# A change to a kernel

A Trainium2 kernel in raw Bass. Each change is traced through the code before it is run; then its result is given, and at the end why.

## The inputs

From the reference program:

~~~python
D_MODEL = 1024
BATCH = 1
SEQ = 512
DEPTH = 2
GRID_W = 64
CTX_LEN = 256
N_MIXERS = 2
N_FNET_LAYERS = (DEPTH + 1) // 2
N_RWKV_LAYERS = DEPTH // 2
N_VRES_LAYERS = N_RWKV_LAYERS - 1
FNET_GROUPS = 4
FNET_GROUP_DIM = D_MODEL // FNET_GROUPS
HEAD_SIZE = 64
N_HEADS = D_MODEL // HEAD_SIZE
D_DECAY_LORA = 64
D_AAA_LORA = 64
D_MV_LORA = 32
D_GATE_LORA = 128
N_DIRS = 2
N_EXPERTS = 16
D_EXPERT = 1024
CAPACITY_FACTOR = 2
NORM_EPS = 1e-6
LNX_EPS = 64e-5
HEAD_DIM = 64
N_GROUP_HEADS = 4
GROUP_WIDTH = N_GROUP_HEADS * HEAD_DIM
MIX_WIDTH = 4 * GROUP_WIDTH
MLA_Q_RANK = 256
MLA_KV_RANK = 128
MLA_NOPE = 64
MLA_ROPE = 32
MLA_V = 64
SWA_KV_HEADS = 2
SWA_WINDOW = 128
IDX_HEADS = 8
IDX_DIM = 32
DSA_TOPK = 256
FOX_HEADS = 4
D_FF = 4 * D_MODEL
ROPE_THETA = 10000.0
Q_BLOCK = 128
EPS = 1e-6
IN_WIDTH = sum(IN_SPLITS)
_drawn_inputs = setup_inputs
def setup_inputs(seed=0):
    out = dict(first_inputs(seed))
    for name, value in second_inputs(seed + 1).items():
        if name != "x":
            out[name + "_2"] = value
    return out
def setup_inputs(seed=0):
    import zlib
    import numpy as np
    out = dict(_drawn_inputs(seed))
    spreads = {}
    factors = {'ada_b': 3.033,
     'fnet_bo': 7.535,
     'rw_w1': 3.38,
     'rw_w2': 3.361,
     'rw_lnx_b': 8.0,
     'mla_q_norm_2': 8.0,
     'mla_kv_norm_2': 5.794,
     'swa_sinks_2': 8.0,
     'fox_b_f_2': 3.88}
    for name, (base, spread) in spreads.items():
        noise = np.random.default_rng([zlib.crc32(name.encode()), seed]).standard_normal(out[name].shape)
        drawn = base * np.exp(spread * noise) if base else spread * noise
        out[name] = __import__('jax').numpy.asarray(drawn.astype(out[name].dtype))
    for name, factor in factors.items():
        out[name] = (out[name] * factor).astype(out[name].dtype)
    return out
~~~

## The kernel

This version passes the check below. Parts that the changes do not touch are left out, as marked.

~~~python
import concourse.bass as bass
from concourse import mybir
from contextlib import ExitStack, contextmanager
import math
import numpy as np
D = 1024
KT = D // 128
NX, NC = 512, 256
NE = 16
CAPX, CAPC = 2 * NX // NE, 2 * NC // NE
FILL = CAPX + CAPC
HALF = 512
RING = 3
ADA_SLABS, FNET_SLABS, EXPERT_SLABS, RWKV_SLABS, LAYER_SLABS = 24, 4, 6, 10, 24
SLABS = ADA_SLABS + FNET_SLABS + 2 * NE * EXPERT_SLABS + RWKV_SLABS + 2 * LAYER_SLABS
WORK = 24 * 1024 + 256
LORA_SLAB = ADA_SLABS + FNET_SLABS + NE * EXPERT_SLABS + 7
CH, GC = 64, 4
NCH, NCX = (NX + NC) // CH, NX // CH
HEADS = 4
TOPK = 128
NEG = -1e30
F_TILES = 18
TM_W = 652
VEC = {}
# ... lines 26 to 30 left out
NVEC = _n
# ... lines 32 to 46 left out
PER = {
# ... lines 48 to 54 left out
    def __init__(self):
        self.n = 0
        self.loops = []
    def at(self, more=0):
        v = self.n + more
        for i, per in self.loops:
            v = i * per + v
        return v
def place_in(order, name):
    return order.index(name) + 1
class Side:
    def __init__(self, eng, K):
        self.eng, self.K = eng, K
        self.t = {k: Tally() for k in ("slab", "filled", "fed", "asked", "answered", "afilled", "masked", "weighted", "normalised")}
        self.bank, self.abank, self.width = 0, 0, 8
    def add(self, name):
        self.t[name].n += 1
        return 1
    def next(self, name):
        self.t[name].n += 1
        return self.t[name].at()
    def first_bank(self):
        self.bank = 0
        return self.t["filled"].at()
    def reuses(self):
        return self.bank >= self.width
    def reused(self):
        return self.t["filled"].at(1 - self.width)
    def next_bank(self):
        self.bank += 1
        return self.K.banks[(self.bank - 1) % self.width]
    def split_banks(self):
        self.bank, self.abank, self.width = 0, 0, 4
    def next_act_bank(self):
        self.abank += 1
        return self.K.banks[4 + (self.abank - 1) % 4]
    def act_reuses(self):
        return self.abank >= 4
    def act_reused(self):
        return self.t["afilled"].at(-3)
    def mask_value(self, i, no):
        return i * PER["pair"]["masked"] + no
    def group(self, order, name):
        i, per = self.pair
        return i * per[order] + (self.K.first[order] + place_in(self.K.orders[order], name))
    def slot(self):
        return self.t["slab"].n % RING
    def landed(self):
        turn = self.t["slab"]
        v = 16 * (turn.n // RING + 1)
        for i, per in turn.loops:
            v = i * (16 * per // RING) + v
        return v
    def next_slab(self):
        self.t["slab"].n += 1
        return self.K.ring[(self.t["slab"].n - 1) % RING]
    @contextmanager
    def loop(self, name, turns):
        first = {k: t.n for k, t in self.t.items()}
        with self.eng.Fori(0, turns) as i:
            for k, t in self.t.items():
                t.loops.append((i, PER[name].get(k, 0)))
            yield i
            for k, t in self.t.items():
                t.loops.pop()
                got = t.n - first[k]
                if got and got != PER[name].get(k, 0):
                    self.K.wrong.add((name, k, got))
                if got:
                    t.n = first[k] + PER[name].get(k, 0) * turns
def build(nc, slabs_d, vecs_d, tabs1_d, tabs2_d, aux_d, x_d, ctx_d, out_d, spill_d):
    f32 = mybir.dt.float32
    ALU = mybir.AluOpType
    ACT = mybir.ActivationFunctionType
    AX = mybir.AxisListType.X
    stack = ExitStack()
    with stack:
        def sb(name, shape):
            return stack.enter_context(nc.sbuf_tensor(name, shape, f32))
        def sem(name):
            return stack.enter_context(nc.semaphore(name))
# ... lines 136 to 142 left out
        work = sb("work", [128, WORK])
        ksum_t = sb("ksum_t", [128, NX])
        P = [stack.enter_context(nc.psum_tensor(f"bank{i}", [128, 512], f32)) for i in range(8)]
        slab_loaded = [sem(f"slab_loaded{s}") for s in range(RING)]
        filled_act, drained_act, masked, spilled, pe_steps, weighted, normalised = (sem(n) for n in ("filled_act", "drained_act", "masked", "spilled", "pe_steps", "weighted", "normalised"))
        slab_used, filled, drained, fed, mix_used = (sem(n) for n in ("slab_used", "filled", "drained", "fed", "mix_used"))
        asked, answered, tables_loaded, aux_loaded, stored = (sem(n) for n in ("asked", "answered", "tables_loaded", "aux_loaded", "stored"))
# ... lines 150 to 153 left out
        def vec(name):
            return vecs[:, VEC[name][0]:VEC[name][1]]
        def tab(name):
            return tabs1[:, TAB1[name][0]:TAB1[name][1]]
        def cut(whole, at, *shape):
            n = math.prod(shape)
            v = whole[:, at:at + n]
            if len(shape) == 2:
                v = v.rearrange("p (a b) -> p a b", a=shape[0])
            if len(shape) == 3:
                v = v.rearrange("p (a b c) -> p a b c", a=shape[0], b=shape[1])
            return v
        def flat(t):
            return t[:, :, :].rearrange("p a b -> p (a b)")
        ident, ones, headones = tab("ident"), tab("ones"), tab("headones")
        levels = tab("level").rearrange("p (d l c) -> p d l c", d=2, l=6)
        strict = tab("strict").rearrange("p (d c) -> p d c", d=2)
        incl = tab("incl").rearrange("p (d c) -> p d c", d=2)
        norm_g = vec("norm_g").rearrange("p (l j k) -> p l j k", l=2, j=2)
        mixes = vec("mix").rearrange("p (j k) -> p j k", j=6)
# ... lines 174 to 181 left out
        AB = cut(work, 0, 6, 4 * 512)
        htok = cut(work, 0, 6, D)
        o = 6 * D
        aff_wide, o = cut(work, o, 6, NE + 2), o + 6 * (NE + 2)
        stok, o = cut(work, o, 6, NE + 2), o + 6 * (NE + 2)
        aff = aff_wide[:, :, 0:NE]
        amax, o = cut(work, o, 6), o + 6
        affe, o = cut(work, o, 2, 6), o + 12
        affT, o = cut(work, o, 768), o + 768
        left, o = cut(work, o, 768), o + 768
        slot, o = cut(work, o, 768), o + 768
        top8, o = cut(work, o, 8), o + 8
        pickx, o = [cut(work, o + j * 4 * CAPX, 4, CAPX) for j in range(2)], o + 8 * CAPX
        pickc, o = [cut(work, o + j * 2 * CAPC, 2, CAPC) for j in range(2)], o + 4 * CAPC
        eselx, o = cut(work, o, 2 * CAPX), o + 2 * CAPX
        eselc, o = cut(work, o, 2 * CAPC), o + 2 * CAPC
        xsT, o = [cut(work, o + j * KT * 96, KT, 96) for j in range(2)], o + 2 * KT * 96
        hid, o = [cut(work, o + j * KT * 96, KT, 96) for j in range(2)], o + 2 * KT * 96
        gact, o = cut(work, o, 4, 96), o + 4 * 96
        putx, o = cut(work, o, NX), o + NX
        putc, o = cut(work, o, NC), o + NC
        gate, o = cut(work, o, 2), o + 2
        ysx, o = cut(work, o, D), o + D
        ysc, o = cut(work, o, D), o + D
        ones768, o = cut(work, o, 768), o + 768
        Rx, o = cut(work, 0, KT, NX), KT * NX
# ... lines 208 to 217 left out
        NT, MT, QB, QK, BK, AM = ([] for _ in range(6))
# ... lines 219 to 239 left out
        XX = [z.rearrange("p (x c n) -> p x c n", x=2, c=NCH) for z in (rxf[:, 0:1536], scaled[0])]
        X, XT = ([z[:, j, :, :] for z in XX] for j in range(2))
        T = MT
        NL = [rxf[:, 1536 + j * 768:1536 + (j + 1) * 768].rearrange("p (c n) -> p c n", c=NCH) for j in range(2)]
        WU = [z.rearrange("p (c n) -> p c n", c=NCH) for z in (rxf[:, 1536:3072], scaled[1])]
# ... lines 245 to 248 left out
        Z = [Zs[:, d * CH:(d + 1) * CH] for d in range(2)]
# ... lines 250 to 259 left out
        def tab2(name):
            return tabs2[:, TAB2[name][0]:TAB2[name][1]]
# ... lines 262 to 272 left out
        ring_in = flat(ring[(SLABS - 2 * LAYER_SLABS + 5) % RING])
        SS, PTs = ([z, cut(ring_in, j * HEADS * NX, HEADS, NX)] for j, z in enumerate((S, PT)))
        score, rest, keep = Fm[:, 0, :], Fm[:, 1, :], Fm[:, 2, :]
        cumk = rcf.rearrange("p (h n) -> p h n", h=HEADS)
# ... lines 277 to 280 left out
        mx, mxn, sums, esink = ([hcf[:, at + 4 * j:at + 4 * j + 4] for at in (1344, 1920)] for j in range(4))
# ... lines 282 to 284 left out
        OT = hx
        def heads(v):
            out = []
            for h in range(HEADS):
                r, r32 = 64 * (h % 2), 32 * h
                rows, rows32 = slice(r, r + 64), slice(r32, r32 + 32)
                if v == "mla":
                    out.append(([(QN, h // 2, KN, h // 2, rows), (QR, None, Fm, 16, rows32)],
                                (VA, 128 * (h // 2)), h // 2, rows))
                elif v == "swa":
                    out.append(([(Fm, 3 + h // 2, Fm, 5, rows)], (VT, 0), 2 + h // 2, rows))
                elif v == "dsa":
                    out.append(([(Fm, 6 + h // 2, Fm, 8 + h // 2, rows)], (VT, 128 + 128 * (h // 2)), 4 + h // 2, rows))
                else:
                    out.append(([(Fm, 12 + h // 2, Fm, 14 + h // 2, rows)], (VT, 384 + 128 * (h // 2)), 6 + h // 2, rows))
            return out
        SCALE = {"mla": 96 ** -0.5, "swa": 64 ** -0.5, "dsa": 64 ** -0.5, "fox": 64 ** -0.5}
        VARIANTS = ("mla", "swa", "dsa", "fox")
        ROPED = [(Fm, 3, 64), (Fm, 4, 64), (Fm, 5, 64), (Fm, 6, 64), (Fm, 7, 64), (Fm, 8, 64), (Fm, 9, 64),
                 (QR, None, 32), (Fm, 10, 32), (Fm, 11, 32), (Fm, 16, 32), (Fm, 17, 32)]
        def tile(t, j):
            return t if j is None else t[:, j, :]
        def span(v, i):
            return (128 * max(0, i - 1) if v == "swa" else 0), 128 * (i + 1)
        ATTENTION = [(v, i) for v in VARIANTS for i in range(4)]
        CHAIN = [tuple(range(NCH)), (3, 2, 1, 0) + tuple(range(NCH - 1, 3, -1))]
        BATCHES = [slice(GC * b, GC * b + GC) for b in range(3)]
        def gathers(ctx):
            return (range(0, 4), range(4, KT)) if ctx else (range(0, KT),)
        UNITS = [(d_, bi_, b_) for d_ in range(2) for bi_, b_ in enumerate(BATCHES)]
        PAIR_DVE = [("sum", 0), ("sum", 1)] + [("vt", b_) for b_ in range(3)]
        PAIR_DVE += [(n_, d_, b_) for d_, b_, _ in UNITS for n_ in ("NT", "MT")]
        PAIR_DVE += [("X0", d_, b_) for d_, b_, _ in UNITS]
        PAIR_DVE += [("XX", d_, l_, b_) for l_ in range(1, 6) for d_, b_, _ in UNITS]
        PAIR_DVE += [(n_, d_, b_) for d_, b_, _ in UNITS for n_ in ("AR", "Bc", "Y0") if b_ or n_ != "Y0"]
        PAIR_ACT = [("pre", d_, j_) for d_ in range(2) for j_ in range(4)]
        PAIR_ACT += [(n_, d_, b_) for d_, b_, _ in UNITS for n_ in ("BK", "At")]
        PAIR_ACT += [("MV", d_, b_) for d_, b_, _ in UNITS]
        PAIR_ACT += [("T", d_, l_, b_) for l_ in range(1, 6) for d_, b_, _ in UNITS]
        PAIR_ACT += [("WU", d_, b_) for d_, b_, _ in UNITS]
        def mask_no(d, l, b):
            return 6 * l + 3 * d + b + 1
        W_MIX = [(1, "w", 1, 1), (4, "a", 1, 1), (5, "g", 1, 1), (0, "r", 4, 2), (2, "k", 4, 2), (3, "v", 4, 2)]
# ... lines 328 to 345 left out
        def _(pe):
            me = Side(pe, K)
            t = me.t
            def mm(out, lhsT, rhs, k, n):
                return pe.matmul(out, lhsT, rhs, start=(k == 0), stop=(k == n - 1))
            def square_sums(parts):
                pe.wait_ge(fed, me.next("fed"))
                pe.wait_ge(drained, me.first_bank())
                for sq, n, w in parts:
                    if me.reuses():
                        pe.wait_ge(drained, me.reused())
                    b = me.next_bank()
                    for k in range(n):
                        m = mm(b[:, 0:w], ones, sq[:, k, 0:w], k, n)
                    m.then_inc(filled, me.add("filled"))
            def transposed(parts):
                if me.reuses():
                    pe.wait_ge(drained, me.reused())
                b = me.next_bank()
                for in_, rows, at in parts:
                    m = pe.transpose(b[0:in_.shape[1], at:at + rows], in_, ident[0:rows, 0:rows])
                m.then_inc(filled, me.add("filled"))
            def dense(src, segs, then=None):
                pe.wait_ge(slab_loaded[me.slot()], me.landed())
                w = me.next_slab()
                for j in range(4):
                    for h, n in segs:
                        if me.reuses():
                            pe.wait_ge(drained, me.reused())
                        b = me.next_bank()
                        for k in range(KT):
                            m = mm(b[:, 0:n], w[:, k, j * 128:(j + 1) * 128], h[:, k, :], k, KT)
                        m.then_inc(filled, me.add("filled"))
                pe.drain().then_inc(slab_used, 1)
            pe.wait_ge(tables_loaded, 64)
            pe.wait_ge(answered, 1)
            def ada_slab(n):
                pe.wait_ge(slab_loaded[me.slot()], me.landed())
                w = me.next_slab()
                for k in range(KT):
                    m = mm(P[n][0:2, :], cs[:, k, :], w[:, k, :], k, KT)
                m.then_inc(filled, me.add("filled"))
                pe.drain().then_inc(slab_used, 1)
# ... lines 389 to 402 left out
            pe.wait_ge(drained, me.first_bank())
            pe.wait_ge(slab_loaded[me.slot()], me.landed())
            w = me.next_slab()
            wf = w[:, :, :].rearrange("p a b -> p (a b)")
# ... lines 407 to 416 left out
            pe.wait_ge(drained, me.first_bank())
            pe.wait_ge(slab_loaded[me.slot()], me.landed())
            wx = me.next_slab()
            for f in range(KT):
                g, half = f // 2, f % 2
                for seg, tiles in ((0, range(0, 4)), (1, range(4, 6))):
# ... lines 423 to 426 left out
                    for part in range(2):
                        for j, tt in enumerate(tiles):
                            at = g * 512 + part * 256 + half * 128
                            if seg == 0:
                                rhs, wdt = wx[:, part * 4 + j, :], NX
                            else:
                                rhs, wdt = wf[:, 1024 + (part * 2 + j) * 256:1024 + (part * 2 + j + 1) * 256], NC
                            m = mm(b[:, 0:wdt], AB[:, tt, at:at + 128], rhs, n, 2 * len(tiles))
                            n += 1
                    m.then_inc(filled, me.add("filled"))
# ... lines 437 to 441 left out
            def moe(l, ctx):
                tiles = 6 if ctx else 4
                S_ = CAPX + CAPC if ctx else CAPX
                W = NX + NC * ctx
# ... lines 446 to 448 left out
                def htile(k, tt):
                    return hx[:, k, tt * 128:(tt + 1) * 128] if tt < 4 else hc[:, k, (tt - 4) * 128:(tt - 3) * 128]
# ... lines 451 to 457 left out
                for tt in range(tiles):
                    for half in range(2):
                        transposed([(htile(4 * half + j, tt), 128, 128 * j) for j in range(4)])
                pe.wait_ge(fed, me.next("fed"))
                transposed([(aff[:, tt, :], 128, 128 * tt) for tt in range(4)])
# ... lines 463 to 468 left out
                for tt in range(tiles):
                    m = pe.transpose(b[:, tt * NE:(tt + 1) * NE], slot[0:NE, tt * 128:(tt + 1) * 128], ident[0:NE, 0:NE])
                m.then_inc(filled, me.add("filled"))
                pe.wait_ge(fed, me.next("fed"))
                pe.wait_ge(drained, me.first_bank())
                def bank():
                    pe.wait_ge(drained, me.reused())
                    return me.next_bank()
                def slab():
                    pe.wait_ge(slab_loaded[me.slot()], me.landed())
                    return me.next_slab()
                with me.loop("expert_ctx" if ctx else "expert", NE // 2):
                    for j in range(2):
                        for fs in gathers(ctx):
                            b = bank()
                            for q, f in enumerate(fs):
                                cols = slice(f * 128, (f + 1) * 128)
                                for tt in range(4):
                                    m = mm(b[:, q * S_:q * S_ + CAPX], htok[:, tt, cols], pickx[j][:, tt, :], tt, 4)
                                if ctx:
                                    for tt in range(2):
                                        m = mm(b[:, q * S_ + CAPX:(q + 1) * S_], htok[:, 4 + tt, cols], pickc[j][:, tt, :], tt, 2)
                            m.then_inc(filled, me.add("filled"))
                    b = bank()
                    for j in range(2):
                        for tt in range(4):
                            m = mm(b[0:CAPX, j:j + 1], pickx[j][:, tt, :], affe[:, j, tt:tt + 1], tt, 4)
                    m.then_inc(filled, me.add("filled"))
                    if ctx:
                        b = bank()
                        for j in range(2):
                            for tt in range(2):
                                m = mm(b[CAPX:S_, j:j + 1], pickc[j][:, tt, :], affe[:, j, 4 + tt:5 + tt], tt, 2)
                        m.then_inc(filled, me.add("filled"))
                    mm(bank()[:, 0:NX], eselx[0:NE, :], slot[0:NE, 0:NX], 0, 1).then_inc(filled, me.add("filled"))
                    if ctx:
                        mm(bank()[0:2 * CAPC, 0:NC], eselc[0:NE, :], slot[0:NE, NX:W], 0, 1).then_inc(filled, me.add("filled"))
                    for j in range(2):
                        pe.wait_ge(fed, me.next("fed"))
                        for _ in range(4):
                            w = slab()
                            b = bank()
                            for m4 in range(4):
                                for k in range(KT):
                                    m = mm(b[:, m4 * FILL:(m4 + 1) * FILL], w[:, k, m4 * 128:(m4 + 1) * 128], xsT[j][:, k, :], k, KT)
                            m.then_inc(filled, me.add("filled"))
                            pe.drain().then_inc(slab_used, 1)
                    me.add("fed")
                    for half in range(2):
                        for j in range(2):
                            if half == 0:
                                pe.wait_ge(fed, me.next("fed"))
                            w = slab()
                            b = bank()
                            for k in range(KT):
                                m = mm(b[0:S_, :], hid[j][:, k, 0:S_], w[:, k, :], k, KT)
                            m.then_inc(filled, me.add("filled"))
                            pe.drain().then_inc(slab_used, 1)
                    for half in range(2):
                        pe.wait_ge(fed, me.next("fed"))
                        for f in range(4 * half, 4 * half + 4):
                            mm(bank()[:, :], ysx[:, f * 128:(f + 1) * 128], putx, 0, 1).then_inc(filled, me.add("filled"))
                            if ctx and f % 2:
                                b = bank()
                                for q in range(2):
                                    m = mm(b[:, q * NC:(q + 1) * NC], ysc[0:2 * CAPC, (f - 1 + q) * 128:(f + q) * 128], putc[0:2 * CAPC, :], 0, 1)
                                m.then_inc(filled, me.add("filled"))
                pe.wait_ge(drained, me.first_bank())
            moe(0, True)
            square_sums([(sqx, KT, NX), (sqc, KT, NC)])
            pe.wait_ge(slab_loaded[me.slot()], me.landed())
            lora = me.next_slab()
            for j, what, mt, ns in W_MIX:
                segs = [(256, NX)] if what in "rg" else [(256, NX), (0, NC)]
                for half in range(ns):
                    if what in "wag":
                        w, first = lora, 128 * "wag".index(what)
                    else:
                        pe.wait_ge(slab_loaded[me.slot()], me.landed())
                        w, first = me.next_slab(), 0
                    pe.wait_ge(drained, me.first_bank())
                    banks = {(m4, at): me.next_bank() for m4 in range(mt) for at, _ in segs}
                    for k in range(KT):
# ... lines 552 to 558 left out
                        if k < KT - 1:
                            m.then_inc(mix_used, 1)
                    if what not in "wav":
                        pe.drain().then_inc(slab_used, 1)
            pe.wait_ge(slab_loaded[me.slot()], me.landed())
            me.next_slab()
            K.first = {"dve": t["filled"].n, "act": t["afilled"].n}
            K.orders = {"dve": PAIR_DVE, "act": PAIR_ACT}
            two = (slice(0, 64), slice(64, 128))
            def heads2(out, lhsT, rhs, k=0, n=1):
                for r in two:
                    m = pe.matmul(out[r], lhsT[r], rhs[r], start=(k == 0), stop=(k == n - 1))
                return m
            def turn2(out, in_):
                lower, upper = two
                pe.transpose(out[lower], in_[lower], eye2[lower])
                return pe.matmul(out[upper], in_[upper], eye2[upper], start=True, stop=True)
            with me.loop("pair", KT) as i:
# ... lines 577 to 591 left out
                for d in range(2):
                    rows = two[d]
                    for lhsT, rhs in ((w2p, HW), (a2p, HA)):
                        for a, n in ((0, NC), (NC, NX)):
                            if me.act_reuses():
                                pe.wait_ge(drained_act, me.act_reused())
                            mm(me.next_act_bank()[:, 0:n], lhsT[rows, :], rhs[rows, a:a + n], 0, 1).then_inc(filled_act, me.add("afilled"))
                for d in range(2):
                    pe.wait_ge(fed, me.next("fed"))
# ... lines 601 to 728 left out
            with me.loop("layer", 2):
# ... lines 730 to 732 left out
                for sl in range(5):
                    pe.wait_ge(slab_loaded[me.slot()], me.landed())
                    w = me.next_slab()
                    for j in range(4 if sl < 4 else 2):
# ... lines 737 to 742 left out
                    if sl < 4:
                        pe.drain().then_inc(slab_used, 1)
                pe.wait_ge(slab_loaded[me.slot()], me.landed())
                w5 = me.next_slab()
                for ww, c0, n in ((w, 256, 256), (w5, 0, TM_W - 256)):
# ... lines 748 to 790 left out
                    mm(b[:, :], tab2(f"rot{d}"), tile(tl, j), 0, 1).then_inc(filled, me.add("filled"))
# ... lines 792 to 803 left out
                def scores(v, i):
                    k0, k1 = span(v, i)
                    q = slice(128 * i, 128 * i + 128)
                    if v == "dsa" and i > 0:
                        for h in range(8):
                            rows = slice(32 * (h % 4), 32 * (h % 4) + 32)
                            pe.wait_ge(drained, me.reused())
                            mm(me.next_bank()[:, 0:k1], Fm[rows, 10 + h // 4, q], Fm[rows, 17, 0:k1], 0, 1).then_inc(filled, me.add("filled"))
                    for parts, _, _, _ in heads(v):
                        for qt, qj, kt_, kj, rows in parts:
                            if me.reuses():
                                pe.wait_ge(drained, me.reused())
                            b = me.next_bank()
                            mm(b[:, 0:k1 - k0], tile(qt, qj)[rows, q], tile(kt_, kj)[rows, k0:k1], 0, 1).then_inc(filled, me.add("filled"))
                scores(*ATTENTION[0])
                scores(*ATTENTION[1])
# ... lines 820 to 850 left out
                pe.wait_ge(drained, me.first_bank())
                for half in range(2):
                    banks = [me.next_bank() for _ in range(4)]
                    for kg in range(4):
                        pe.wait_ge(slab_loaded[me.slot()], me.landed())
                        w = me.next_slab()
                        for j in range(4):
# ... lines 858 to 864 left out
        def _(act):
            me = Side(act, K)
            t = me.t
            def root(x):
                act.wait_ge(asked, me.next("asked"))
                act.activation(x, x, ACT.Sqrt)
                act.drain().then_inc(answered, me.add("answered"))
# ... lines 872 to 875 left out
            def moe(l, ctx):
                tiles = 6 if ctx else 4
                S_ = CAPX + CAPC if ctx else CAPX
                root(rstd[:, 0:NX + NC * ctx])
                act.wait_ge(asked, me.next("asked"))
                act.activation(aff[:, 0:tiles, :], aff[:, 0:tiles, :], ACT.Exp)
                act.drain().then_inc(answered, me.add("answered"))
                me.first_bank()
                with me.loop("expert_ctx" if ctx else "expert", NE // 2):
                    me.bank += 2 * len(gathers(ctx)) + (4 if ctx else 2)
                    for _ in range(4):
                        b, _ = me.next_bank(), me.next_bank()
                        act.wait_ge(asked, me.next("asked"))
                        act.activation(gact[:, :, 0:S_], b[:, 0:4 * FILL].rearrange("p (a b) -> p a b", a=4)[:, :, 0:S_], ACT.Silu)
                        act.drain().then_inc(answered, me.add("answered"))
            moe(0, True)
            root(rstd)
            act.wait_ge(asked, me.next("asked"))
            act.dma_start(spill_d, rxf).then_inc(spilled, 16)
# ... lines 895 to 959 left out
                def exponentials(u):
                    v, i = ATTENTION[u]
                    n = span(v, i)[1] - span(v, i)[0]
                    act.wait_ge(asked, me.next("asked"))
                    for h in range(HEADS):
                        act.activation(SS[u % 2][:, h, 0:n], SS[u % 2][:, h, 0:n], ACT.Exp, bias=mxn[u % 2][:, h:h + 1], accum_out=sums[u % 2][:, h:h + 1])
                    if v == "swa":
                        act.activation(esink[u % 2], esink[u % 2], ACT.Exp)
                    act.drain().then_inc(answered, me.add("answered"))
# ... lines 969 to 985 left out
        def _(v):
            me = Side(v, K)
            t = me.t
            def pass_on():
                v.memset(cell, 0.0)
            def tt(out, a, b, op):
                v.tensor_tensor(out, a, b, op)
            def ts(out, a, s1, op0, s2=None, op1=None):
                if op1 is None:
                    v.tensor_scalar(out, a, s1, None, op0)
                else:
                    v.tensor_scalar(out, a, s1, s2, op0, op1)
            def stt(out, a, s, b, op0, op1):
                v.scalar_tensor_tensor(out, a, s, b, op0, op1)
            def bc(x, *shape):
                return x.to_broadcast(list(shape))
            def inverse_roots(parts, root, eps):
                at = 0
                for w, n in parts:
                    v.wait_ge(filled, me.next("filled"))
                    b = me.next_bank()
                    ts(root[:, at:at + w], b[:, 0:w], 1.0 / n, ALU.mult, eps, ALU.add)
                    v.drain().then_inc(drained, 1)
                    at += w
                v.drain().then_inc(asked, me.add("asked"))
                v.wait_ge(answered, me.next("answered"))
                v.reciprocal(root[:, 0:at], root[:, 0:at])
                v.drain()
# ... lines 1014 to 1031 left out
            def modulated(l, which):
                return lambda k, j: (mod[:, l, 3 * which + 1, k, j:j + 1], mod[:, l, 3 * which, k, j:j + 1])
# ... lines 1034 to 1085 left out
            def moe(l, ctx):
                tiles = 6 if ctx else 4
                S_ = CAPX + CAPC if ctx else CAPX
                W = NX + NC * ctx
# ... lines 1090 to 1106 left out
                v.drain()
                tt(af, af, bc(am.unsqueeze(2), 128, tiles, NE), ALU.mult)
                v.drain().then_inc(fed, me.add("fed"))
                for tile_ in range(tiles):
                    for half in range(2):
                        v.wait_ge(filled, me.next("filled"))
                        b = me.next_bank()
                        v.tensor_copy(htok[:, tile_, half * 512:(half + 1) * 512], b[:, :])
                        v.drain().then_inc(drained, 1)
                v.wait_ge(filled, me.next("filled"))
# ... lines 1117 to 1125 left out
                v.tensor_copy(left[0:NE, 0:W], affT[0:NE, 0:W])
                for a, n, cap, first in ((0, NX, CAPX, 0.0), (NX, NC, CAPC, float(CAPX)))[:1 + ctx]:
                    part = left[0:NE, a:a + n]
                    for _ in range(cap // 8):
# ... lines 1130 to 1133 left out
                v.drain()
                ts(left[0:NE, 0:W], left[0:NE, 0:W], -1.0, ALU.is_equal)
                v.drain()
                for a, n, first in ((0, NX, 0.0), (NX, NC, float(CAPX)))[:1 + ctx]:
                    v.tensor_tensor_scan(slot[0:NE, a:a + n], ones768[0:NE, a:a + n], left[0:NE, a:a + n], first, ALU.mult, ALU.add)
                v.drain()
                tt(slot[0:NE, 0:W], slot[0:NE, 0:W], left[0:NE, 0:W], ALU.mult)
                v.drain()
                ts(slot[0:NE, 0:W], slot[0:NE, 0:W], -1.0, ALU.add)
                v.drain().then_inc(fed, me.add("fed"))
                v.wait_ge(filled, me.next("filled"))
                b = me.next_bank()
                v.tensor_copy(stok[:, 0:tiles, 0:NE], b[:, 0:tiles * NE].rearrange("p (t e) -> p t e", e=NE))
                v.drain().then_inc(drained, 1)
                v.memset(aff_wide[:, :, NE:NE + 2], 0.0)
                v.memset(stok[:, :, NE:NE + 2], -1.0)
                v.drain()
                def picks(first):
                    for j in range(2):
                        tt(pickx[j][:, :, :], bc(tab("iota_row")[:, 0:CAPX].unsqueeze(1), 128, 4, CAPX),
                           bc(stok[:, 0:4, bass.ds(first + j, 1)], 128, 4, CAPX), ALU.is_equal)
                        if ctx:
                            tt(pickc[j][:, :, :], bc(tab("iota_row")[:, CAPX:CAPX + CAPC].unsqueeze(1), 128, 2, CAPC),
                               bc(stok[:, 4:6, bass.ds(first + j, 1)], 128, 2, CAPC), ALU.is_equal)
                            v.tensor_copy(eselc[0:NE, j * CAPC:(j + 1) * CAPC], bc(ident[0:NE, bass.ds(first + j, 1)], NE, CAPC))
                        v.tensor_copy(eselx[0:NE, j * CAPX:(j + 1) * CAPX], bc(ident[0:NE, bass.ds(first + j, 1)], NE, CAPX))
                        v.tensor_copy(affe[:, j, 0:tiles].unsqueeze(2), aff_wide[:, 0:tiles, bass.ds(first + j, 1)])
                    v.drain().then_inc(fed, me.add("fed"))
                if not ctx:
                    for j in range(2):
                        v.memset(xsT[j][:, :, CAPX:FILL], 0.0)
                picks(0)
                me.first_bank()
                with me.loop("expert_ctx" if ctx else "expert", NE // 2) as e:
                    for j in range(2):
                        for fs in gathers(ctx):
                            v.wait_ge(filled, me.next("filled"))
                            b = me.next_bank()
                            v.tensor_copy(xsT[j][:, fs[0]:fs[-1] + 1, 0:S_], b[:, 0:len(fs) * S_].rearrange("p (a b) -> p a b", a=len(fs)))
                            v.drain().then_inc(drained, 1)
                        v.drain().then_inc(fed, me.add("fed"))
                    v.wait_ge(filled, me.next("filled"))
                    v.tensor_copy(gate[0:CAPX, :], me.next_bank()[0:CAPX, 0:2])
                    v.drain().then_inc(drained, 1)
                    if ctx:
                        v.wait_ge(filled, me.next("filled"))
                        v.tensor_copy(gate[CAPX:S_, :], me.next_bank()[CAPX:S_, 0:2])
                        v.drain().then_inc(drained, 1)
                    v.wait_ge(filled, me.next("filled"))
                    ts(putx, me.next_bank()[:, 0:NX], tab("iota_col")[:, 0:1], ALU.is_equal)
                    v.drain().then_inc(drained, 1)
                    if ctx:
                        v.wait_ge(filled, me.next("filled"))
                        ts(putc[0:2 * CAPC, :], me.next_bank()[0:2 * CAPC, 0:NC], tab("iota_col")[0:2 * CAPC, 1:2], ALU.is_equal)
                        v.drain().then_inc(drained, 1)
                    picks(e * 2 + 2)
                    for j in range(2):
                        for half in range(2):
                            v.wait_ge(filled, me.next("filled"))
                            me.next_bank()
                            v.wait_ge(filled, me.next("filled"))
                            bu = me.next_bank()
                            pass_on()
                            v.drain().then_inc(asked, me.add("asked"))
                            v.wait_ge(answered, me.next("answered"))
                            tt(hid[j][:, 4 * half:4 * half + 4, 0:S_], gact[:, :, 0:S_], bu[:, 0:4 * FILL].rearrange("p (a b) -> p a b", a=4)[:, :, 0:S_], ALU.mult)
                            v.drain().then_inc(drained, 2)
                        v.drain().then_inc(fed, me.add("fed"))
                    for half in range(2):
                        cols = slice(half * 512, (half + 1) * 512)
                        for j in range(2):
                            v.wait_ge(filled, me.next("filled"))
                            b = me.next_bank()
                            ts(ysx[j * CAPX:(j + 1) * CAPX, cols], b[0:CAPX, :], gate[0:CAPX, j:j + 1], ALU.mult)
                            if ctx:
                                ts(ysc[j * CAPC:(j + 1) * CAPC, cols], b[CAPX:S_, :], gate[CAPX:S_, j:j + 1], ALU.mult)
                            v.drain().then_inc(drained, 1)
                        v.drain().then_inc(fed, me.add("fed"))
                    for f in range(KT):
                        v.wait_ge(filled, me.next("filled"))
                        b = me.next_bank()
                        stt(resx[:, f, :], b[:, :], mod[:, l, 5, f, 0:1], resx[:, f, :], ALU.mult, ALU.add)
                        v.drain().then_inc(drained, 1)
                        if ctx and f % 2:
                            v.wait_ge(filled, me.next("filled"))
# ... lines 1219 to 1228 left out
            def shifted(k):
                g = hxg[:, k, :, :]
                src, dst, edge = [
                    ((slice(None), slice(0, 63)), (slice(None), slice(1, 64)), (slice(None), slice(0, 1))),
                    ((slice(None), slice(1, 64)), (slice(None), slice(0, 63)), (slice(None), slice(63, 64))),
                    ((slice(0, 7), slice(None)), (slice(1, 8), slice(None)), (slice(0, 1), slice(None))),
                    ((slice(1, 8), slice(None)), (slice(0, 7), slice(None)), (slice(7, 8), slice(None)))][k // 2]
                tt(dxg[:, dst[0], dst[1]], g[:, src[0], src[1]], g[:, dst[0], dst[1]], ALU.subtract)
                ts(dxg[:, edge[0], edge[1]], g[:, edge[0], edge[1]], -1.0, ALU.mult)
                c = hc[:, k, :]
                s, d, e = ((slice(0, NC - 1), slice(1, NC), slice(0, 1)) if k < KT // 2 else
                           (slice(1, NC), slice(0, NC - 1), slice(NC - 1, NC)))
                tt(dc[:, d], c[:, s], c[:, d], ALU.subtract)
                ts(dc[:, e], c[:, e], -1.0, ALU.mult)
            stream = 0
            v.drain().then_inc(asked, me.add("asked"))
            for j, what, mt, ns in W_MIX:
                for half in range(ns):
                    me.first_bank()
                    for k in range(KT):
# ... lines 1249 to 1476 left out
            with me.loop("layer", 2) as l:
# ... lines 1478 to 1544 left out
                def weights(u):
                    v.wait_ge(answered, me.next("answered"))
                    if ATTENTION[u][0] == "swa":
                        tt(sums[u % 2], sums[u % 2], esink[u % 2], ALU.add)
                        v.drain()
                    v.reciprocal(sums[u % 2], sums[u % 2])
                    v.drain().then_inc(weighted, 1)
                def logits(u):
                    va, i = ATTENTION[u]
                    S = SS[u % 2]
# ... lines 1555 to 1699 left out
        half = d // 2
# ... lines 1701 to 1720 left out
    def seq(T):
        m = np.arange(T)
        a = 2 * np.pi * (np.outer(m, m) % T) / T
        r = 1.0 / math.sqrt(T * 256)
        both = np.stack([np.cos(a) * r, -np.sin(a) * r])
        return both.reshape(2, T // 128, 128, T).transpose(2, 0, 1, 3).reshape(128, -1)
# ... lines 1727 to 1730 left out
def lay_out(i):
# ... lines 1732 to 1736 left out
    def add(w):
        nonlocal n
        k, cols = w.shape
        for c in range(0, cols, 512):
            part = w[:, c:c + 512]
            slabs[n].reshape(128, 8, 512)[:, 0:k // 128, 0:part.shape[1]] = part.reshape(k // 128, 128, -1).transpose(1, 0, 2)
            n += 1
    def moe(l):
        for e in range(0, NE, 2):
            for j in range(2):
                for h in range(2):
                    add(g["moe_wg"][l, e + j][:, 512 * h:512 * h + 512])
                    add(g["moe_wu"][l, e + j][:, 512 * h:512 * h + 512])
            for h in range(2):
                for j in range(2):
                    add(g["moe_wd"][l, e + j][:, 512 * h:512 * h + 512])
# ... lines 1753 to 1769 left out
    cols = [np.arange(e - s, e) for s, e in zip(sizes, ends)]
    (acq, ackv, akr, bq, bk, bv, cq, ck, cv, cqi, cki, cw, dq, dk, dv, df) = cols
    swap = np.concatenate([np.arange(64 * h, 64 * h + 64) for h in (0, 2, 1, 3)])
    order = np.concatenate([acq, ackv, bq[swap], bk, cq, ck, cqi, dq, dk, np.tile(akr, 4), np.tile(cki, 4), bv, cv, dv, cw, df])
# ... lines 1774 to 1788 left out
    def tiles(v):
        return v.reshape(-1, 128).T
    def rows(v):
        return np.broadcast_to(v.reshape(1, -1), (128, v.size))
    parts = {
# ... lines 1794 to 1807 left out
def kernel(**inputs):
# ... lines 1809 to 1814 left out
    args = [nc.dram_tensor(name, a.shape, _mybir.dt.from_np(a.dtype), kind="ExternalInput").ap() for name, a in arrays.items()]
    out = nc.dram_tensor("outT", (D, NX), _mybir.dt.float32, kind="ExternalOutput").ap()
    spill = nc.dram_tensor("spill", (128, KT * NX), _mybir.dt.float32, kind="Internal").ap()
# ... lines 1818 to 1821 left out
~~~

## The check

Each version is built for the chip and then run in the instruction-level simulator with its race detector on. The run must end, and the outputs must be finite and agree with the reference within bounds. A version can fail by a data race, a semaphore race, a deadlock, NaN or inf, wrong values, a read of memory that it has not written, or a refusal by the build. The simulator fills memory that was never written with NaN and refuses most reads of bytes that still belong to an earlier tile.

## Change 1, to the kernel above

~~~diff
--- before.py
+++ after.py
@@ -191,8 +191,10 @@
         left, o = cut(work, o, 768), o + 768
         slot, o = cut(work, o, 768), o + 768
         top8, o = cut(work, o, 8), o + 8
-        pickx, o = [cut(work, o + j * 4 * CAPX, 4, CAPX) for j in range(2)], o + 8 * CAPX
-        pickc, o = [cut(work, o + j * 2 * CAPC, 2, CAPC) for j in range(2)], o + 4 * CAPC
+        pickx, o = cut(work, o, 4, 2 * CAPX), o + 8 * CAPX
+        pickc, o = cut(work, o, 2, 2 * CAPC), o + 4 * CAPC
+        xtok, o = cut(work, o, D), o + D
+        ctok, o = cut(work, o, D // 2), o + D // 2
         eselx, o = cut(work, o, 2 * CAPX), o + 2 * CAPX
         eselc, o = cut(work, o, 2 * CAPC), o + 2 * CAPC
         xsT, o = [cut(work, o + j * KT * 96, KT, 96) for j in range(2)], o + 2 * KT * 96
@@ -309,8 +311,6 @@
         ATTENTION = [(v, i) for v in VARIANTS for i in range(4)]
         CHAIN = [tuple(range(NCH)), (3, 2, 1, 0) + tuple(range(NCH - 1, 3, -1))]
         BATCHES = [slice(GC * b, GC * b + GC) for b in range(3)]
-        def gathers(ctx):
-            return (range(0, 4), range(4, KT)) if ctx else (range(0, KT),)
         UNITS = [(d_, bi_, b_) for d_ in range(2) for bi_, b_ in enumerate(BATCHES)]
         PAIR_DVE = [("sum", 0), ("sum", 1)] + [("vt", b_) for b_ in range(3)]
         PAIR_DVE += [(n_, d_, b_) for d_, b_, _ in UNITS for n_ in ("NT", "MT")]
@@ -478,33 +478,46 @@
                     pe.wait_ge(slab_loaded[me.slot()], me.landed())
                     return me.next_slab()
                 with me.loop("expert_ctx" if ctx else "expert", NE // 2):
-                    for j in range(2):
-                        for fs in gathers(ctx):
-                            b = bank()
-                            for q, f in enumerate(fs):
-                                cols = slice(f * 128, (f + 1) * 128)
-                                for tt in range(4):
-                                    m = mm(b[:, q * S_:q * S_ + CAPX], htok[:, tt, cols], pickx[j][:, tt, :], tt, 4)
-                                if ctx:
-                                    for tt in range(2):
-                                        m = mm(b[:, q * S_ + CAPX:(q + 1) * S_], htok[:, 4 + tt, cols], pickc[j][:, tt, :], tt, 2)
-                            m.then_inc(filled, me.add("filled"))
+                    for half in range(2):
+                        b = bank()
+                        for tt in range(4):
+                            m = mm(b[:, :], pickx[:, tt, :], htok[:, tt, half * 512:(half + 1) * 512], tt, 4)
+                        m.then_inc(filled, me.add("filled"))
+                    if ctx:
+                        b = bank()
+                        for half in range(2):
+                            for tt in range(2):
+                                m = mm(b[half * 64:half * 64 + 64, :], pickc[:, tt, :], htok[:, 4 + tt, half * 512:(half + 1) * 512], tt, 2)
+                        m.then_inc(filled, me.add("filled"))
                     b = bank()
                     for j in range(2):
                         for tt in range(4):
-                            m = mm(b[0:CAPX, j:j + 1], pickx[j][:, tt, :], affe[:, j, tt:tt + 1], tt, 4)
+                            out = b[0:CAPX, j:j + 1] if ctx else b[j * CAPX:(j + 1) * CAPX, 0:1]
+                            m = mm(out, pickx[:, tt, j * CAPX:(j + 1) * CAPX], affe[:, j, tt:tt + 1], tt, 4)
+                        if ctx:
+                            for tt in range(2):
+                                m = mm(b[CAPX:S_, j:j + 1], pickc[:, tt, j * CAPC:(j + 1) * CAPC], affe[:, j, 4 + tt:5 + tt], tt, 2)
+                    if ctx:
+                        m = mm(b[0:2 * CAPC, NC:2 * NC], eselc[0:NE, :], slot[0:NE, NX:W], 0, 1)
                     m.then_inc(filled, me.add("filled"))
+                    mm(bank()[:, 0:NX], eselx[0:NE, :], slot[0:NE, 0:NX], 0, 1).then_inc(filled, me.add("filled"))
+                    pe.wait_ge(fed, me.next("fed"))
+                    for half in range(2):
+                        b = bank()
+                        for q in range(4):
+                            m = pe.transpose(b[:, q * 128:(q + 1) * 128], xtok[:, half * 512 + q * 128:half * 512 + (q + 1) * 128], ident)
+                        m.then_inc(filled, me.add("filled"))
                     if ctx:
                         b = bank()
-                        for j in range(2):
-                            for tt in range(2):
-                                m = mm(b[CAPX:S_, j:j + 1], pickc[j][:, tt, :], affe[:, j, 4 + tt:5 + tt], tt, 2)
+                        pe.sem_inc(pe_steps)
+                        for f in range(KT):
+                            if f == 4:
+                                pe.drain()
+                            rows = slice(f // 4 * 64, f // 4 * 64 + 64)
+                            m = pe.transpose(b[:, f * 64:(f + 1) * 64], ctok[rows, f % 4 * 128:(f % 4 + 1) * 128], ident[rows, rows])
                         m.then_inc(filled, me.add("filled"))
-                    mm(bank()[:, 0:NX], eselx[0:NE, :], slot[0:NE, 0:NX], 0, 1).then_inc(filled, me.add("filled"))
-                    if ctx:
-                        mm(bank()[0:2 * CAPC, 0:NC], eselc[0:NE, :], slot[0:NE, NX:W], 0, 1).then_inc(filled, me.add("filled"))
+                    pe.wait_ge(fed, me.next("fed"))
                     for j in range(2):
-                        pe.wait_ge(fed, me.next("fed"))
                         for _ in range(4):
                             w = slab()
                             b = bank()
@@ -519,10 +532,13 @@
                             if half == 0:
                                 pe.wait_ge(fed, me.next("fed"))
                             w = slab()
-                            b = bank()
+                            if ctx or j == 0:
+                                b = bank()
+                            rows = slice(0, S_) if ctx else slice(j * CAPX, (j + 1) * CAPX)
                             for k in range(KT):
-                                m = mm(b[0:S_, :], hid[j][:, k, 0:S_], w[:, k, :], k, KT)
-                            m.then_inc(filled, me.add("filled"))
+                                m = mm(b[rows, :], hid[j][:, k, 0:S_], w[:, k, :], k, KT)
+                            if ctx or j:
+                                m.then_inc(filled, me.add("filled"))
                             pe.drain().then_inc(slab_used, 1)
                     for half in range(2):
                         pe.wait_ge(fed, me.next("fed"))
@@ -882,7 +898,7 @@
                 act.drain().then_inc(answered, me.add("answered"))
                 me.first_bank()
                 with me.loop("expert_ctx" if ctx else "expert", NE // 2):
-                    me.bank += 2 * len(gathers(ctx)) + (4 if ctx else 2)
+                    me.bank += 8 if ctx else 6
                     for _ in range(4):
                         b, _ = me.next_bank(), me.next_bank()
                         act.wait_ge(asked, me.next("asked"))
@@ -1150,10 +1166,10 @@
                 v.drain()
                 def picks(first):
                     for j in range(2):
-                        tt(pickx[j][:, :, :], bc(tab("iota_row")[:, 0:CAPX].unsqueeze(1), 128, 4, CAPX),
+                        tt(pickx[:, :, j * CAPX:(j + 1) * CAPX], bc(tab("iota_row")[:, 0:CAPX].unsqueeze(1), 128, 4, CAPX),
                            bc(stok[:, 0:4, bass.ds(first + j, 1)], 128, 4, CAPX), ALU.is_equal)
                         if ctx:
-                            tt(pickc[j][:, :, :], bc(tab("iota_row")[:, CAPX:CAPX + CAPC].unsqueeze(1), 128, 2, CAPC),
+                            tt(pickc[:, :, j * CAPC:(j + 1) * CAPC], bc(tab("iota_row")[:, CAPX:CAPX + CAPC].unsqueeze(1), 128, 2, CAPC),
                                bc(stok[:, 4:6, bass.ds(first + j, 1)], 128, 2, CAPC), ALU.is_equal)
                             v.tensor_copy(eselc[0:NE, j * CAPC:(j + 1) * CAPC], bc(ident[0:NE, bass.ds(first + j, 1)], NE, CAPC))
                         v.tensor_copy(eselx[0:NE, j * CAPX:(j + 1) * CAPX], bc(ident[0:NE, bass.ds(first + j, 1)], NE, CAPX))
@@ -1165,27 +1181,39 @@
                 picks(0)
                 me.first_bank()
                 with me.loop("expert_ctx" if ctx else "expert", NE // 2) as e:
-                    for j in range(2):
-                        for fs in gathers(ctx):
-                            v.wait_ge(filled, me.next("filled"))
-                            b = me.next_bank()
-                            v.tensor_copy(xsT[j][:, fs[0]:fs[-1] + 1, 0:S_], b[:, 0:len(fs) * S_].rearrange("p (a b) -> p a b", a=len(fs)))
-                            v.drain().then_inc(drained, 1)
-                        v.drain().then_inc(fed, me.add("fed"))
-                    v.wait_ge(filled, me.next("filled"))
-                    v.tensor_copy(gate[0:CAPX, :], me.next_bank()[0:CAPX, 0:2])
-                    v.drain().then_inc(drained, 1)
+                    for half in range(2):
+                        v.wait_ge(filled, me.next("filled"))
+                        v.tensor_copy(xtok[:, half * 512:(half + 1) * 512], me.next_bank()[:, :])
+                        v.drain().then_inc(drained, 1)
                     if ctx:
                         v.wait_ge(filled, me.next("filled"))
-                        v.tensor_copy(gate[CAPX:S_, :], me.next_bank()[CAPX:S_, 0:2])
+                        v.tensor_copy(ctok, me.next_bank()[:, :])
                         v.drain().then_inc(drained, 1)
+                    v.drain().then_inc(fed, me.add("fed"))
+                    v.wait_ge(filled, me.next("filled"))
+                    b = me.next_bank()
+                    if ctx:
+                        v.tensor_copy(gate[0:S_, :], b[0:S_, 0:2])
+                        ts(putc[0:2 * CAPC, :], b[0:2 * CAPC, NC:2 * NC], tab("iota_col")[0:2 * CAPC, 1:2], ALU.is_equal)
+                    else:
+                        v.tensor_copy(gate[:, 0:1], b[:, 0:1])
+                    v.drain().then_inc(drained, 1)
                     v.wait_ge(filled, me.next("filled"))
                     ts(putx, me.next_bank()[:, 0:NX], tab("iota_col")[:, 0:1], ALU.is_equal)
                     v.drain().then_inc(drained, 1)
+                    for half in range(2):
+                        v.wait_ge(filled, me.next("filled"))
+                        b = me.next_bank()[:, :].rearrange("p (f s) -> p f s", f=4)
+                        for j in range(2):
+                            v.tensor_copy(xsT[j][:, 4 * half:4 * half + 4, 0:CAPX], b[:, :, j * CAPX:(j + 1) * CAPX])
+                        v.drain().then_inc(drained, 1)
                     if ctx:
                         v.wait_ge(filled, me.next("filled"))
-                        ts(putc[0:2 * CAPC, :], me.next_bank()[0:2 * CAPC, 0:NC], tab("iota_col")[0:2 * CAPC, 1:2], ALU.is_equal)
+                        b = me.next_bank()[:, :].rearrange("p (f s) -> p f s", f=KT)
+                        for j in range(2):
+                            v.tensor_copy(xsT[j][:, :, CAPX:S_], b[:, :, j * CAPC:(j + 1) * CAPC])
                         v.drain().then_inc(drained, 1)
+                    v.drain().then_inc(fed, me.add("fed"))
                     picks(e * 2 + 2)
                     for j in range(2):
                         for half in range(2):
@@ -1201,12 +1229,15 @@
                         v.drain().then_inc(fed, me.add("fed"))
                     for half in range(2):
                         cols = slice(half * 512, (half + 1) * 512)
-                        for j in range(2):
+                        if not ctx:
+                            v.wait_ge(filled, me.next("filled"))
+                            ts(ysx[:, cols], me.next_bank()[:, :], gate[:, 0:1], ALU.mult)
+                            v.drain().then_inc(drained, 1)
+                        for j in range(2 * ctx):
                             v.wait_ge(filled, me.next("filled"))
                             b = me.next_bank()
                             ts(ysx[j * CAPX:(j + 1) * CAPX, cols], b[0:CAPX, :], gate[0:CAPX, j:j + 1], ALU.mult)
-                            if ctx:
-                                ts(ysc[j * CAPC:(j + 1) * CAPC, cols], b[CAPX:S_, :], gate[CAPX:S_, j:j + 1], ALU.mult)
+                            ts(ysc[j * CAPC:(j + 1) * CAPC, cols], b[CAPX:S_, :], gate[CAPX:S_, j:j + 1], ALU.mult)
                             v.drain().then_inc(drained, 1)
                         v.drain().then_inc(fed, me.add("fed"))
                     for f in range(KT):
~~~

### Trace

1. The hunks in the diff's order.
- Layout: `pickx`, `pickc` become joint tiles for both experts; `xtok` (1024 words) and `ctok` (512) are inserted in `work`.
- `gathers` is deleted.
- PE gather: picks become the stationary operand and tokens move. The gate bank also takes the context gates and the `eselc` product. Transposes build `xsT`; `pe.sem_inc(pe_steps)` and a bare `pe.drain()` are added.
- PE down projection: without context, both experts share a bank at partitions 0:64 and 64:128.
- ACT: the bank skip is 8 or 6.
- `picks`: new slices. DVE loop: copies to `xtok`, `ctok`, `gate`, `putc`, `putx` and `xsT`, with two `fed` increments. DVE down projection: one wide multiply without context.

2. Space and aliasing inside `work`. CAPX=64, CAPC=32. Through `top8` the offset is 8690; `pickx` ends at 9202, `pickc` at 9330, `xtok` at 10354, `ctok` at 10866, `eselx` at 10994, `eselc` at 11058, `xsT` at 12594, `hid` at 14130, `gact` at 14514, `putx` at 15026, `putc` at 15282, `gate` at 15284, `ysx` at 16308, `ysc` at 17332 and `ones768` at 18100. WORK is 24832, so it fits. `Rx` restarts at 0; later cuts are left out and decide nothing visible here.

3. Does the `filled` count still match the unprinted `PER`? Old context trip: 4 gathers, 2 gates, 2 put selectors, 8, 4 and 12, making 32. New: 2 + 1 token banks, 1 gate, 1 `putx`, 2 + 1 transposes, making 8, then 8, 4 and 12, again 32. Old trip without context: 2+1+1+8+4+8 = 24. New: 2+1+1+2+8+2+8 = 24. Both are multiples of 8, so bank numbers repeat every trip. ACT skips 8 or 6, which equals the banks before the expert slabs.

4. `fed`. DVE per trip: tokens copied, `xsT` ready, picks, two `hid`, two `ysx` halves, 7 in all; the old count was also 7. PE has `next`, `next`, `add`, then two and two, 7. Trip 0 values relative to entry: PE waits 1 before transposing, 2 before the expert slabs, skips 3, then 4, 5, 6, 7. In a middle trip and the last (e=7), each value is shifted by 7e. DVE raises them in this order.

5. Can the early PE wait deadlock? PE fills token banks, gate and `putx` before `pe.wait_ge(fed, ...)`. DVE raises that `fed` after only the token banks. Afterwards DVE waits for gate and `putx`, already issued, then for the transposes. The cycle is absent. Slabs are still 12 per trip, each followed by `slab_used`, and ring order is unchanged.

6. Bank reuse. `bank()` waits for `drained` at the filled count minus 7. For trip 1's first context bank this is 32-7=25 relative to entry: the eighth-previous bank has been drained. In the shared down bank `bank()` is called only at j=0 and `filled` rises only at j=1; one bank, one fill, one drain. The accounting holds.

7. Write-after-read on picks. DVE overwrites `pickx`, `pickc`, `affe`, `eselx` and `eselc` in `picks(e * 2 + 2)`. Before it, DVE has waited for the token, gate and `putx` fills. Those matmuls are all the readers, and the Trainium skill's TensorE page states that matmuls complete in program order. `xtok` and `ctok` are rewritten in the next trip only after that trip's token fills, which follow the old transposes. `xsT` likewise follows the old expert matmuls.

8. Token banks. `b[:, :]` is 128 slots by 512 features. The context bank has half 0 in partitions 0:64 and half 1 in 64:128, 512 columns each. Each `start` clears only its own quadrants, by the PSUM page. `ctok` reads all 128 partitions, all written.

9. Gate bank. With context, columns 0 and 1 in partitions 0:64, then the same columns in 64:96, then columns 256:512 in 0:64. Each accumulation closes before the next `start` in its quadrants. Clearing bits leaves data, so the gates survive. DVE reads `b[0:96,0:2]` and `b[0:64,256:512]`, both fully written. The K=16 product uses rows beginning at 0, overlapped by the earlier full-row matmuls rather than a disjoint row tile. Without context, column 0 covers all 128 partitions.

10. Transposes of `xtok`: partition j*64+s becomes column j*64+s in block f. The view `(f s)` with f=4 sends `j * CAPX` slices to `xsT[j]`, features 4*half to 4*half+3. For context, f<4 takes rows 0:64, f≥4 rows 64:128, identity `ident[rows, rows]`; f=0 fills 0:64, f=4 256:320, f=7 448:512. `xsT[j][:, :, 64:96]` gets all eight. Without context those columns keep the memset zeros.

11. Could row tiles 0 and 64 collide in that context bank? The PSUM page says different row tiles writing one bank and quadrant at once raise a collision. At f==4 stands `pe.drain()`, and the same page says drain waits for full idleness. Transposes 4 to 7 are behind it, so the pair is separated. The preceding bank is a different one.

12. What does `pe.sem_inc(pe_steps)` disturb? It adds 8 in the context layer. No printed line waits on `pe_steps`; any use lies in left-out lines. If such waits are absolute from zero, the extra counts would release them early. That cannot be established from the printed code.

13. Down projection without context: j=0 writes partitions 0:64, j=1 64:128, with separate zero-region quadrants. DVE multiplies the bank by `gate[:, 0:1]` into `ysx[:, cols]`, where partition 64+s holds expert 1's gate. Its row in `putx` uses `iota_col` column 0 and joint `eselx`, as before. `gate[:, 1]` is not read there. With context, `range(2 * ctx)` gives two turns with the old operands.

14. DVE hazards: `gate` and `putc` are followed by a drain before use; `xsT` is drained before `fed`. Every new PSUM access is by TensorE or VectorE in fp32, with starts at 0, 64 or their columns.

15. Weighing: counts, banks, shapes and orders close. The riskiest new access is the two-row-tile transpose into one bank, closed by the `pe.drain()` at `f == 4`. The residue is the unseen use of `pe_steps`. The forecast is a pass.

Verdict before the run: it passes the check (chance of passing: 71 in 100).

### Result

The version passed the check.

## Why change 1 passed

A near version failed with a data race:

~~~text
PsumBankConflict: PSUM bank conflict (core 0): PE WRITE(bank7) and the earlier PE WRITE(bank7) both use PSUM bank 7, partitions 0-31, and nothing orders them: the earlier instruction is PE instruction #738 and engine PE is only synchronized with PE instructions through #712. PSUM collision: two Tensor Engine matmuls from different row tiles (stationary operands at SBUF partitions 0 and 64, tiling mode 64x128) write the same PSUM bank quadrant (partitions 0-127 and 0-127) without ordering. The PE array runs different row tiles of one tiling mode concurrently; on trn2 this is NRT error 1004 (PSUM_COLLISION) at 4 or more fp32 columns per matmul and silently wrong sums at 1-2 columns.
[cut]
~~~

From that version to this one:

~~~diff
--- before.py
+++ after.py
@@ -512,4 +512,6 @@
                         pe.sem_inc(pe_steps)
                         for f in range(KT):
+                            if f == 4:
+                                pe.drain()
                             rows = slice(f // 4 * 64, f // 4 * 64 + 64)
                             m = pe.transpose(b[:, f * 64:(f + 1) * 64], ctok[rows, f % 4 * 128:(f % 4 + 1) * 128], ident[rows, rows])
~~~

The weakest place is the new context transpose bank. For f 0 to 3, `ctok[rows, ...]` supplies partitions 0:64. For f 4 to 7 it supplies 64:128. Every output spans all 128 partitions of one bank. The PE array may run different row tiles of one mode concurrently, and no data dependency separates them. The line that orders them is `pe.drain()` under `if f == 4:`. The Trainium skill's PSUM page says a drain waits for the engine to go fully idle.

The near version differs only by lacking those two lines, and it has the same `pe.sem_inc(pe_steps)`, so that increment does not order the halves. Its message reports stationary operands at SBUF partitions 0 and 64 in mode 64x128, both writing bank 7. Counting the trip's banks from 0 gives tokens 0 and 1, context tokens 2, gate 3, `putx` 4, transposes 5 and 6, and context transposes 7. The pair is a low-half transpose against a high-half one, since the added drain parts just those two groups; the message numbers only the earlier, #738.

The deciding rule is in the message and on the PSUM page: different row tiles of one tiling mode must not write one bank and quadrant unordered. The rest holds by count: 32 or 24 fills per trip and 7 `fed`, both as before.

On a chip. No chip run of this version is shown, and a pass in the simulator leaves that open.

The trace in hindsight. Step 11 decided it: it named the two row tiles, the bank and the `pe.drain()` that parts them, which the near run confirms.

Step 9 is false in its order: "columns 0 and 1 in partitions 0:64, then the same columns in 64:96". The `j` loop writes column 0 in 0:64, then column 0 in 64:96, then column 1 in each. The conclusion survives, since every group closes before the next starts in its quadrants.

The counts in steps 2, 3, 4 and 6 recompute as written. Step 12 rested on left-out lines; the pass settles that the 8 extra `pe_steps` increments break no wait in the simulated run. Step 3's unprinted `PER` was inferred from the old totals, and the pass agrees.

To carry over. When transposes or matmuls of one tiling mode whose stationary operands start at different partition halves are packed into one PSUM bank with overlapping output quadrants, look for a PE drain, or a PE wait that covers the earlier half, between the halves; program order on the queue, or a bare semaphore increment, does not separate row tiles of one tiling mode.
